# A change to a kernel

A Trainium2 kernel in Tile. Each change is traced through the code before it is run; then its result is given, and at the end why.

## The inputs

From the reference program:

~~~python
D_MODEL = 1024
BATCH = 1
SEQ = 2048
DEPTH = 1
HEAD_DIM = 64
N_Q_HEADS = 8
N_KV_HEADS = 2
Q_PER_KV = N_Q_HEADS // N_KV_HEADS
ATTN_WIDTH = N_Q_HEADS * HEAD_DIM
KV_WIDTH = N_KV_HEADS * HEAD_DIM
WINDOW = 128
ATTN_BLOCK = 128
ROPE_THETA = 10000.0
SSM_HEADS = 8
SSM_HEAD_DIM = 64
SSM_WIDTH = SSM_HEADS * SSM_HEAD_DIM
SSM_GROUPS = 2
HEADS_PER_GROUP = SSM_HEADS // SSM_GROUPS
D_STATE = 128
CONV_WIDTH = 4
CHUNK = 128
CONV_CH = SSM_WIDTH + 2 * SSM_GROUPS * D_STATE
MIX_WIDTH = ATTN_WIDTH + SSM_WIDTH
IN_PROJ = ATTN_WIDTH + 2 * KV_WIDTH + SSM_WIDTH + CONV_CH + SSM_HEADS
D_FF = -(-8 * D_MODEL // (3 * 256)) * 256
N_MOD = 6
EPS = 1e-6
kernel_name = "hymba_swa_sink_ssd_adaln_layer"
~~~

The reference program's inputs, by name, type and shape:

~~~text
x: float32 [1, 2048, 1024]
c: float32 [1, 1024]
positions: int32 [1, 2048]
w_ada: float32 [1, 1024, 6144]
b_ada: float32 [1, 6144]
norm1_w: float32 [1, 1024]
w_in: float32 [1, 1024, 2312]
conv_w: float32 [1, 4, 1024]
conv_b: float32 [1, 1024]
dt_bias: float32 [1, 8]
a_log: float32 [1, 8]
d_skip: float32 [1, 8]
attn_sinks: float32 [1, 8]
ssm_norm_w: float32 [1, 512]
w_out: float32 [1, 1024, 1024]
norm2_w: float32 [1, 1024]
w_gate_up: float32 [1, 1024, 5632]
w_down: float32 [1, 2816, 1024]
final_norm_w: float32 [1024]
~~~

## The kernel

This version passes the check below. Parts that the changes do not touch are left out, as marked.

~~~python
import math
from contextlib import ExitStack, nullcontext
import numpy as np
import concourse.bass as bass
import concourse.tile as tile
from concourse import mybir
from concourse.masks import make_identity
from concourse._compat import with_exitstack
F32 = mybir.dt.float32
F32R = mybir.dt.float32r
I32 = mybir.dt.int32
AF = mybir.ActivationFunctionType
ALU = mybir.AluOpType
P = 128
S = 2048
D = 1024
KT = D // P
T = 512
NB = S // T
NT = T // P
FF = 2816
NF = FF // P
G = 4
EPS = 1e-6
NEG = -1e30
RAW, SPLIT = 5, 6
TMP, M1, M2, M4 = 8, 3, 8, 4
MIX, RATIO_UP = 1.1, 0.64
HALF = 32
ROPE_THETA = 10000.0
# ... lines 31 to 33 left out
PI_IN = float(np.nextafter(np.float32(math.pi), np.float32(0)))
ROUND = 1.5 * 2.0 ** 23
@with_exitstack
def hymba_layer(ctx, tc, xT, crow, pos, wada, wadk, vecs, rows, wq, wkv, wz, wx, wo, wgu, wd4, wd2, outT):
    nc = tc.nc
    cst = ctx.enter_context(tc.tile_pool(name="cst", bufs=1))
    wt = ctx.enter_context(tc.tile_pool(name="wt", bufs=1))
    fw = ctx.enter_context(tc.tile_pool(name="fw", bufs=1))
    mixing, projecting, widening = ExitStack(), ExitStack(), ExitStack()
    sb = mixing.enter_context(tc.tile_pool(name="mix", bufs=1, side="right"))
    xp = widening.enter_context(tc.tile_pool(name="mxp", bufs=1))
    ip = projecting.enter_context(tc.tile_pool(name="inp", bufs=1, side="right"))
    pp = ctx.enter_context(tc.tile_pool(name="pp", bufs=1, space=bass.MemoryType.PSUM))
    dr = ctx.enter_context(tc.tile_pool(name="dr", bufs=1, space=bass.MemoryType.DRAM))
    def big(tag, bufs, dt=F32, pool=sb):
        return pool.tile([P, T], dt, name=tag, tag=tag, bufs=bufs)
    def pair(tag, bufs, dt=F32R, pool=sb):
        two = pool.tile([P, 2, T], dt, name=tag, tag=tag, bufs=bufs)
        return two[:, 0, :], two[:, 1, :]
    def bank(tag, bufs):
        return pp.tile([P, T], F32, name=tag, tag=tag, bufs=bufs)
    def dense():
        return bank("d", 4)
    def side_bank(i):
        return bank(("am", "at", "sm", "st")[i], 1)
    def tmp():
        return big("t", TMP, pool=fw)
    def sums(pool=fw):
        return big("acc", 1, pool=pool)
    class tiles:
        def __init__(self, pool, n1, n2, n4):
            self.pool, self.n1, self.n2, self.n4 = pool, n1, n2, n4
        def m1(self):
            return small([P, 2 * P], "m1", self.n1, pool=self.pool)
        def m2(self):
            return big("m2", self.n2, pool=self.pool)
        def m4(self):
            return self.pool.tile([P, 2, T], F32R, name="m4", tag="m4", bufs=self.n4)
    common, extra = tiles(sb, M1, M2, M4), tiles(xp, 3, 9, 4)
    def norm_bank():
        return dense()
    def small(shape, name, bufs=2, dt=F32, pool=sb):
        return pool.tile(shape, dt, name=name, tag=name, bufs=bufs)
    def const(shape, name, dt=F32, pool=sb):
        return pool.tile(shape, dt, name=name, tag=name, bufs=1)
# ... lines 79 to 90 left out
    ones = const([P, P], "ones", pool=cst)
# ... lines 92 to 103 left out
    for before in (amask[:, 0:P], amask[:, 2 * P:3 * P]):
# ... lines 105 to 116 left out
    def silu_c(i):
        cs, th = csil[:, i * T:(i + 1) * T], common.m2()
        nc.scalar.activation(th, cs, AF.Tanh, scale=0.5)
        nc.vector.scalar_tensor_tensor(cs, th, 1.0, cs, ALU.add, ALU.mult)
    def silu_columns():
        th = tmp()[:, 0:KT]
        nc.scalar.activation(th, ccol, AF.Tanh, scale=0.5)
        nc.vector.scalar_tensor_tensor(ccol, th, 1.0, ccol, ALU.add, ALU.mult)
    mod = const([P, 48], "mod", pool=cst)
    def ada(i, m):
        w = m().rearrange("p h t -> p (h t)").bitcast(F32)
        nc.sync.dma_start(w, wada[i])
        nc.vector.tensor_tensor_reduce(w, w, csil, 0.5, b_ada[:, i:i + 1], ALU.mult, ALU.add, mod[:, i:i + 1])
    def ada_loads(batch, ws):
        for w, src in zip(ws, wadk[batch]):
            nc.sync.dma_start(w.rearrange("p h t -> p (h t)"), src)
        return ws
    def ada_products(ws, out, ks):
        for k in ks:
            nc.tensor.matmul(out[0:1, :], ccol[:, k:k + 1], ws[k // 2][:, k % 2, :], start=k == 0, stop=k == KT - 1)
    def ada_columns(out, turned, d):
        line = tmp()[0:1, :]
        nc.scalar.copy(line, out[0:1, :])
        for j in range(4):
            nc.tensor.matmul(turned[:, 2 * j:2 * j + 2], line[:, j * P:(j + 1) * P], ones[0:1, 0:2], start=True, stop=True)
        got = turned[:, 0:8].rearrange("p (j k) -> p j k", k=2)[:, :, 0]
        for at, src in ((8 + d, got[:, 0:2]), (d, got[:, 2:4])):
            nc.vector.scalar_tensor_tensor(mod[:, at:at + 2], src, 0.5, b_ada[:, at:at + 2], ALU.mult, ALU.add)
        nc.vector.scalar_tensor_tensor(scl1[:, d:d + 2], mod[:, 8 + d:10 + d], 1.0, n1w[:, d:d + 2], ALU.add, ALU.mult)
    def ada_later(i):
        halves = [slice(0, T), slice(T, D)]
        ws = [big("aw", 2, pool=ip) for _ in halves]
        with tc.issue_after(last_fetched.ins):
            for w, hs in zip(ws, halves):
                nc.sync.dma_start(w, wada[i, :, hs])
        for _ in range(2):
            yield
        m, pt = mod[:, i:i + 1], small([P, 1], "part", 2, pool=ip)
        with tc.issue_after(first_done.ins):
            for w, hs, src, dst in zip(ws, halves, (b_ada[:, i:i + 1], pt), (pt, m)):
                nc.vector.tensor_tensor_reduce(w, w, csil[:, hs], 0.5, src, ALU.mult, ALU.add, dst)
        yield
# ... lines 159 to 165 left out
    def rope_tables(lo, hi):
        n = (hi - lo) * HALF
        def work():
            return common.m2()[:, 0:n]
# ... lines 170 to 174 left out
        for dst, turn in ((sin, 0.0), (cos, 0.25)):
# ... lines 176 to 181 left out
            nc.vector.scalar_tensor_tensor(r, k, -TWO_PI_3, r, ALU.mult, ALU.add)
            rope_tables.last = nc.vector.tensor_scalar(r, r, PI_IN, -PI_IN, ALU.min, ALU.max)
            angles.append((dst, r))
        for dst, r in angles:
            nc.scalar.activation(dst[:, lo:hi, :].rearrange("p t j -> p (t j)"), r, AF.Sin)
    def rsqrt(y, ms, n, eng=nc.vector, tag="rsq", pool=cst):
        scr = small([P, 3, n], tag, 1, pool=pool)
        a, b, xh = (scr[:, i, :] for i in range(3))
        nc.vector.tensor_scalar(a.bitcast(I32), ms.bitcast(I32), 1, None, ALU.logical_shift_right)
        nc.vector.tensor_scalar(y.bitcast(I32), a.bitcast(I32), -1.0, float(0x5F3759DF), ALU.mult, ALU.add)
        if eng is nc.gpsimd:
            eng.tensor_scalar(xh, ms, -0.5, 0.0, ALU.mult, ALU.add)
            for _ in range(3):
                eng.tensor_tensor(a, y, y, ALU.mult)
                eng.tensor_tensor(b, a, xh, ALU.mult)
                eng.tensor_scalar(a, b, 1.0, 1.5, ALU.mult, ALU.add)
                eng.tensor_tensor(y, a, y, ALU.mult)
            return
        for _ in range(3):
            nc.vector.tensor_tensor(a, y, y, ALU.mult)
            nc.vector.scalar_tensor_tensor(b, a, -0.5, ms, ALU.mult, ALU.mult)
            nc.vector.scalar_tensor_tensor(y, b, 1.5, y, ALU.add, ALU.mult)
    def split(x, into):
        hi, lo = into
        nc.scalar.activation(hi, x, AF.Copy)
        split.last = nc.vector.tensor_tensor(lo, x, hi.bitcast(F32), ALU.subtract)
        return hi, lo
    split_d = {}
    def weight(src, n, key, store, eng=nc.gpsimd):
        two = wt.tile([P, 2, 528], F32R, name="w", tag="w", bufs=SPLIT)
        hi, lo = two[:, 0, :n], two[:, 1, :n]
        if key in split_d:
            nc.sync.dma_start(two[:, :, :n].bitcast(F32), split_d[key])
            return hi, lo
        raw = wt.tile([P, 528], F32, name="raw", tag="raw", bufs=RAW)
        nc.sync.dma_start(raw[:, :n], src)
        nc.scalar.activation(hi, raw[:, :n], AF.Copy)
        eng.tensor_tensor(lo, raw[:, :n], hi.bitcast(F32), ALU.subtract)
        if store:
            split_d[key] = dr.tile([P, 2, n], F32, name="w_" + "_".join(str(k) for k in key))
            nc.sync.dma_start(split_d[key], two[:, :, :n].bitcast(F32))
        return hi, lo
    def mm3(out, ahi, alo, bhi, blo, first, last):
        nc.tensor.matmul(out, ahi, bhi, start=first, stop=False)
        nc.tensor.matmul(out, ahi, blo, start=False, stop=False)
        mm3.last = nc.tensor.matmul(out, alo, bhi, start=False, stop=last)
    def square_into(acc, x, first, eng=nc.gpsimd, tmp=tmp):
        if first:
            nc.scalar.activation(acc, x, AF.Square)
        else:
            sq = tmp()[:, 0:x.shape[1]]
            nc.scalar.activation(sq, x, AF.Square)
            eng.tensor_tensor(acc, acc, sq, ALU.add)
    def rstd(acc, eng=nc.vector, st=None):
        st, n = norm_bank() if st is None else st, acc.shape[1] // P
        for t in range(n):
            nc.tensor.matmul(st[:, 2 * t:2 * t + 2], acc[:, t * P:(t + 1) * P], ones[:, 0:2], start=True, stop=True)
        return root_of(st, n, eng)
    def root_of(st, n, eng=nc.vector):
        ms = small([P, NT], "ms", 1, pool=cst)[:, 0:n]
        nc.vector.tensor_scalar(ms, st[:, 0:2 * n].rearrange("p (t k) -> p t k", k=2)[:, :, 0], 1.0 / D, EPS,
                                ALU.mult, ALU.add)
        y = small([P, NT], "rstd", 5, pool=cst)[:, 0:n]
        rsqrt(y, ms, n, eng)
        return y
    def quick_root(st, n, pool):
        scr = small([P, 4, NT], "qr", 2, pool=pool)
        ms, root, y, a = (scr[:, i, 0:n] for i in range(4))
        nc.vector.tensor_scalar(ms, st[:, 0:2 * n].rearrange("p (t k) -> p t k", k=2)[:, :, 0], 1.0 / D, EPS,
                                ALU.mult, ALU.add)
        nc.scalar.activation(root, ms, AF.Sqrt)
        nc.vector.reciprocal(y, root)
        nc.vector.tensor_tensor(a, y, y, ALU.mult)
        nc.vector.scalar_tensor_tensor(a, a, -0.5, ms, ALU.mult, ALU.mult)
        nc.vector.scalar_tensor_tensor(y, a, 1.5, y, ALU.add, ALU.mult)
        return y
    def spread(y, eng=nc.vector, bc=None):
        dg, n = tmp(), y.shape[1]
        for t in range(n):
            spread.last = eng.tensor_scalar(dg[:, t * P:(t + 1) * P], ident, y[:, t:t + 1], 0.0, ALU.mult, ALU.add)
        bc = (norm_bank() if bc is None else bc)[:, 0:n * P]
        nc.tensor.matmul(bc, ones, dg[:, 0:n * P], start=True, stop=True)
        return bc
    def modulated(x, bc, scale, shift, into):
        h = tmp()
        nc.vector.scalar_tensor_tensor(h, x, scale, bc, ALU.mult, ALU.mult)
        hi, lo = into
        nc.scalar.activation(hi, h, AF.Identity, bias=shift)
        modulated.last = nc.vector.scalar_tensor_tensor(lo, h, shift, hi.bitcast(F32), ALU.add, ALU.subtract)
        return hi, lo
    def load_x(b, d):
        x = tmp()
        load_x.last = nc.sync.dma_start(x, xT[b, d])
        return x
    def halved(two):
        return two[:, 0, :], two[:, 1, :]
    taken = [0]
    def operand():
        group = taken[0] // 4 % 3
        taken[0] += 1
        return pair(f"hl{group}", 4, pool=xp if group == 2 else ip)
    def norm1(b, h):
        acc = sums()
        for d in range(KT):
            square_into(acc, load_x(b, d), d == 0)
        yield
        y = rstd(acc)
        yield
        bc = big("bc", 1, pool=xp)
        nc.scalar.copy(bc, spread(y))
        yield
        for d in range(KT):
            h.append(modulated(load_x(b, d), bc, scl1[:, d:d + 1], sh1[:, d:d + 1], operand()))
        yield
    q_d = [dr.tile([P, T], F32, name=f"q{t}") for t in range(S // P)]
    z_d = [dr.tile([P, T], F32, name=f"z{t}") for t in range(S // P)]
    kv_d = [dr.tile([P, 2 * P], F32, name=f"kv{t}") for t in range(S // P)]
    xs_d = [dr.tile([8, P, T], F32, name=f"xs{b}") for b in range(NB)]
    dt_of = {}
    def staged():
        return small([P, 256], "so", 6, pool=ip)
    def rope(dst, src, heads, gt, eng=nc.gpsimd):
        s4 = src.rearrange("p (h two j) -> p h two j", two=2, j=HALF)
        d4 = dst.rearrange("p (h two j) -> p h two j", two=2, j=HALF)
        tm = big("s", 3, pool=fw)[:, :heads * 64]
        t4 = tm.rearrange("p (h two j) -> p h two j", two=2, j=HALF)
        c = cos[:, gt, :].unsqueeze(1).broadcast_to([P, heads, HALF])
        s = sin[:, gt, :].unsqueeze(1).broadcast_to([P, heads, HALF])
        for i in range(2):
            nc.vector.tensor_tensor(d4[:, :, i, :], s4[:, :, i, :], c, ALU.mult)
            nc.vector.tensor_tensor(t4[:, :, i, :], s4[:, :, 1 - i, :], s, ALU.mult)
        for i, op in ((0, ALU.subtract), (1, ALU.add)):
            eng.tensor_tensor(d4[:, :, i, :], d4[:, :, i, :], t4[:, :, i, :], op)
    def tokens(b, h, name, srcs, n, toks, bank_of=lambda i: dense()):
        per = 2 if n == 256 else 1
        banks = [bank_of(i) for i in range(len(toks) // per)]
        plan = [(i, t, banks[i // per][:, i % per * n:i % per * n + n]) for i, t in enumerate(toks)]
        for kp in range(KT // 2):
            whi, wlo = weight(srcs[kp], 2 * n, (name, kp), b == (0 if name[0] == "z" else 1) and toks[-1] == NT - 1)
            for e in range(2):
                k, cs = 2 * kp + e, slice(e * n, (e + 1) * n)
                for i, t, out in plan:
                    ts = slice(t * P, (t + 1) * P)
                    mm3(out, h[k][0][:, ts], h[k][1][:, ts], whi[:, cs], wlo[:, cs],
                        k == 0 and i % per == 0, k == KT - 1 and i % per == per - 1)
            if kp < KT // 2 - 1 and (per == 2 or kp % 2):
                yield
        return [(t, out) for _, t, out in plan]
    def queries(b, h):
        yield from two_parts(b, h, "q", wq, lambda part, t, ps: query(b, part, t, ps))
    def query(b, part, t, ps):
        q = staged()
        rope(q, ps, 4, b * NT + t)
        nc.sync.dma_start(q_d[b * NT + t][:, part * 256:part * 256 + 256], q)
    def two_parts(b, h, name, src, done):
        store, banks = b == (0 if name == "z" else 1), [None, None]
        for kh in range(2):
            for part in range(2):
# ... lines 340 to 342 left out
                for kp in (2 * kh, 2 * kh + 1):
                    whi, wlo = weight(src[part][kp], 512, (f"{name}{part}", kp), store)
                    for e in range(2):
                        k, cs = 2 * kp + e, slice(e * 256, (e + 1) * 256)
                        for t, out in enumerate(outs):
                            ts = slice(t * P, (t + 1) * P)
                            mm3(out, h[k][0][:, ts], h[k][1][:, ts], whi[:, cs], wlo[:, cs],
                                k == 0 and t % 2 == 0, k == KT - 1 and t % 2 == 1)
                    if kp % 2 == 0:
                        yield
# ... lines 353 to 356 left out
    def first_columns(h):
        dt_of[0] = small([P, NT, 8], "dt", 3)
        qb, kb = [dense(), dense(), side_bank(2), side_bank(3)], [dense(), dense()]
        for k in range(KT):
            ws, e, ends = first_ws[k // 2], k % 2, (k == 0, k == KT - 1)
            cs, kvs = slice(e * 256, e * 256 + 256), slice(e * 264, e * 264 + 264)
            for t in range(NT):
                ts = slice(t * P, (t + 1) * P)
                for c in range(2):
                    mm3(qb[t][:, c * 256:c * 256 + 256], h[k][0][:, ts], h[k][1][:, ts], ws[c][0][:, cs], ws[c][1][:, cs],
# ... lines 367 to 377 left out
    def key_value(b, t, ps, eng=nc.gpsimd):
        kv = staged()
        rope(kv[:, 0:P], ps[:, 0:P], 2, b * NT + t, eng)
        nc.scalar.copy(kv[:, P:2 * P], ps[:, P:2 * P])
        nc.vector.tensor_tensor(dt_of[b][:, t, :], ps[:, 2 * P:2 * P + 8], dt_bias, ALU.add)
        nc.sync.dma_start(kv_d[b * NT + t], kv)
    def keys_values(b, h, halves=(0, 1), bank_of=lambda i: dense()):
        if b and 0 in halves:
            dt_of[b] = small([P, NT, 8], "dt", 3)
        for half in halves:
            for t, ps in (yield from tokens(b, h, "kv", wkv, 264, (2 * half, 2 * half + 1), bank_of)):
                key_value(b, t, ps)
            yield
# ... lines 391 to 415 left out
    def gated(b, h):
        def gate(part, t, ps):
            z, th = staged(), big("s", 3, pool=fw)[:, 0:256]
            nc.scalar.activation(th, ps, AF.Tanh, scale=0.5)
            nc.vector.scalar_tensor_tensor(z, th, 1.0, ps, ALU.add, ALU.mult)
            nc.sync.dma_start(z_d[b * NT + t][:, part * 256:part * 256 + 256], z)
        yield from two_parts(b, h, "z", wz, gate)
    spill = [dr.tile([8, P, T], F32, name=f"mix{b}") for b in range(NB)]
    mid = [dr.tile([8, P, T], F32, name=f"mid{b}") for b in range(NB)]
# ... lines 425 to 431 left out
        scr = tmp()
# ... lines 433 to 460 left out
    def bc64(v):
        return v.unsqueeze(2).broadcast_to([P, 8, 64])
    def by_head(x):
        return x.rearrange("p (h d) -> p h d", d=64)
# ... lines 465 to 482 left out
        def load(t):
            q, kv = m.m2(), m.m1()
            nc.sync.dma_start(kv, kv_d[b * NT + t])
            nc.sync.dma_start(q, q_d[b * NT + t])
            return q, kv
        held, nxt = None, load(0)
# ... lines 489 to 521 left out
    def load_values(kv, slot):
        v = kv[:, P:2 * P].rearrange("p (r d) -> p r d", d=64)
        vhi, vlo = (v_ring[:, at:at + 256].rearrange("p (r d) -> p r d", d=P)[:, :, 0:64]
                    for at in (slot * 192, (2 + slot) * 192))
        nc.scalar.copy(vhi, v)
        nc.gpsimd.tensor_tensor(vlo, v, vhi.bitcast(F32), ALU.subtract)
    def scores(m, st, qhi, qlo, slots, mask, pair_of):
        mx = st[:, 0, :]
        ns = len(slots)
        mask = mask.rearrange("p (s k) -> p s k", k=P)
        banks = [bank("am", 1), bank("at", 1)]
        for e in range(2):
            js = slice((2 * pair_of + e) * P, (2 * pair_of + e + 1) * P)
            for n, (q, h) in enumerate(((qhi, 0), (qhi, 1), (qlo, 0))):
                for r in range(2):
                    rs = slice(r * 64, (r + 1) * 64)
                    nc.tensor.matmul(banks[r][:, 2 * e * P:(2 * e + ns) * P], q[rs, js],
                                     k_ring[rs, h, 0:ns, :].rearrange("p s k -> p (s k)"), start=e == 0 and n == 0,
                                     stop=e == 1 and n == 2, skip_group_check=True)
        sms = []
        for e in range(2):
            sm = m.m2().rearrange("p (r s k) -> p r s k", r=2, k=P)
            for r in range(2):
                i = 2 * (2 * pair_of + e) + r
                sc = banks[r][:, 2 * e * P:(2 * e + ns) * P].rearrange("p (s k) -> p s k", k=P)
                nc.vector.tensor_tensor_reduce(sm[:, r, 0:ns, :], sc, mask, 1.0, sinks[:, i:i + 1],
                                               ALU.add, ALU.max, mx[:, i:i + 1])
            sms.append(sm)
        return sms
    def probabilities(st, sms, slots, pair_of):
        heads = range(4 * pair_of, 4 * pair_of + 4)
        mx, nm, den, es = (st[:, i, 4 * pair_of:4 * pair_of + 4] for i in range(4))
        ns = len(slots)
        nc.vector.tensor_scalar(nm, mx, -1.0, None, ALU.mult)
        nc.vector.tensor_tensor(es, sinks[:, 4 * pair_of:4 * pair_of + 4], nm, ALU.add)
        for e, i in enumerate(heads):
            sm = sms[i // 2][:, i % 2, 0:ns, :]
            nc.scalar.activation(sm, sm, AF.Exp, bias=nm[:, e:e + 1], accum_out=den[:, e:e + 1])
        nc.scalar.activation(es, es, AF.Exp)
        nc.vector.tensor_tensor(den, den, es, ALU.add)
        nc.vector.reciprocal(den, den)
        for e, i in enumerate(heads):
            sm = sms[i // 2][:, i % 2, 0:ns, :]
            nc.scalar.activation(sm, sm, AF.Copy, scale=den[:, e:e + 1])
    def transposed(sm, pT, ns, at):
        ps = bank(("am", "at")[at], 1)
        for s in range(ns):
            for r in range(2):
                nc.tensor.transpose(ps[:, (2 * s + r) * P:(2 * s + r + 1) * P], sm[:, r, s, :], ident)
        ps = ps[:, :2 * P * ns].rearrange("p (b k) -> p b k", k=P)
        hi, lo = (pT[i][:, 0:2 * ns, at, :] for i in range(2))
        nc.scalar.activation(hi, ps, AF.Copy)
        nc.vector.tensor_tensor(lo, ps, hi.bitcast(F32), ALU.subtract)
    def values(out, pT, slots, half):
        po = bank("am", 1)[:, 0:2 * P]
        for s, slot in enumerate(slots):
            for r in range(2):
                b = 2 * s + r
                vhi, vlo = (v_ring[:, at:at + P] for at in (slot * 192 + r * 64, (2 + slot) * 192 + r * 64))
                phi, plo = (pT[i][:, b].rearrange("p j q -> p (j q)") for i in range(2))
                mm3(po, vhi, vlo, phi, plo, b == 0, b == 2 * len(slots) - 1)
        nc.scalar.copy(out[:, half * 2 * P:(half + 1) * 2 * P], po)
    def ssds(b, stepping, m):
        def load(t):
            xl = m.m4().bitcast(F32).rearrange("p h t -> p (h t)").rearrange("p (c t) -> p c t", c=8)
            z, ts = m.m2(), slice(t * P, (t + 1) * P)
            nc.sync.dma_start(xl, xs_d[b][:, :, ts].rearrange("c p t -> p c t"))
            nc.sync.dma_start(z, z_d[b * NT + t])
            return [xl[:, c, :] for c in range(8)], z
# ... lines 591 to 595 left out
        def factors(t, g):
            hs, u = slice(4 * g, 4 * g + 4), m.m4()
            uhi, ulo = u[:, 0, :], u[:, 1, :]
            nc.vector.tensor_tensor(uhi.rearrange("p (h l) -> p h l", h=4), ub,
                                    ahi[:, t, hs].bitcast(F32).unsqueeze(2).broadcast_to([P, 4, P]), ALU.mult)
            nc.gpsimd.tensor_tensor(ulo.rearrange("p (h l) -> p h l", h=4), ub,
                                    alo[:, t, hs].unsqueeze(2).broadcast_to([P, 4, P]), ALU.mult)
            return uhi, ulo
        def decays(u, cbt):
            sg = bank("sm", 1)
            nc.tensor.matmul(sg, later_r, u[0], start=True, stop=False)
            nc.tensor.matmul(sg, later_r, u[1], start=False, stop=True)
            dm = m.m2()
            nc.scalar.activation(dm, sg, AF.Exp)
            d3 = dm.rearrange("p (h l) -> p h l", h=4)
            nc.vector.tensor_tensor(d3, d3, cbt.unsqueeze(1).broadcast_to([P, 4, P]), ALU.mult)
            return dm
        def turned(y, o, ts):
            ps = bank("st", 1)
            for c in range(4):
                nc.tensor.transpose(ps[:, c * P:(c + 1) * P], y[:, c * P:(c + 1) * P], ident)
            o3 = o.rearrange("p (c t) -> p c t", c=4)
            for c in range(4):
                nc.scalar.activation(o3[:, c, :], ps[:, c * P:(c + 1) * P], AF.Copy, scale=snw[:, c:c + 1])
            nc.sync.dma_start(dst[4:8, :, ts].rearrange("c p t -> p c t"), o3)
        for t in range(NT):
            ts = slice(t * P, (t + 1) * P)
            x, z = nxt
            ecs, edte, etot = (ex[:, i, t, :] for i in range(3))
            u = factors(t, 0)
            ps = bank("st", 1)
            for c in range(4):
                nc.tensor.transpose(ps[:, c * P:(c + 1) * P], x[c], ident)
            xdt, xsd, xdte = m.m2(), m.m2(), m.m2()
            nc.vector.tensor_tensor(by_head(xdt), by_head(ps), bc64(dt[:, t, :]), ALU.mult)
            nc.vector.tensor_tensor(by_head(xsd), by_head(ps), bc64(d_skip), ALU.mult)
            nc.gpsimd.tensor_tensor(by_head(xdte), by_head(xdt), bc64(edte), ALU.mult)
            ps = bank("sm", 1)
            for g in range(2):
                nc.tensor.matmul(ps[:, g * P:(g + 1) * P], x[4 + g], x[6 + g], start=True, stop=True)
            cbt = m.m1().rearrange("p (g l) -> p g l", g=2)
            nc.vector.tensor_tensor(cbt, ps[:, 0:2 * P].rearrange("p (g l) -> p g l", g=2),
                                    upper.unsqueeze(1).broadcast_to([P, 2, P]), ALU.mult)
            yield
            ps = bank("st", 1)
            for g in range(2):
                nc.tensor.transpose(ps[:, g * P:(g + 1) * P], x[4 + g], ident)
            btok = m.m1()
            nc.scalar.copy(btok, ps[:, 0:2 * P])
            ms = [decays(u, cbt[:, 0, :])]
            u = factors(t, 1)
            yield
            if out:
                turned(*out)
                yield
            ms.append(decays(u, cbt[:, 1, :]))
            if t + 1 < NT:
                nxt = load(t + 1)
            old = carry["state"]
            if old is not None:
                y = m.m2()
                yo = bank("st", 1)
                for g in range(2):
                    nc.tensor.matmul(yo[:, g * 256:(g + 1) * 256], x[6 + g], old[:, g * 256:(g + 1) * 256],
                                     start=True, stop=True)
                nc.vector.tensor_tensor(by_head(y), by_head(yo), bc64(ecs), ALU.mult)
                nc.gpsimd.tensor_tensor(y, y, xsd, ALU.add)
            else:
                y = xsd
            yield
            st = bank("st", 1)
            for g in range(2):
                nc.tensor.matmul(st[:, g * 256:(g + 1) * 256], btok[:, g * P:(g + 1) * P],
                                 xdte[:, g * 256:(g + 1) * 256], start=True, stop=True)
            new = big("state", 2)
            if old is not None:
                nc.gpsimd.tensor_tensor(by_head(new), by_head(old), bc64(etot), ALU.mult)
                nc.vector.tensor_tensor(new, new, st, ALU.add)
            else:
                nc.vector.tensor_copy(new, st)
            carry["state"] = new
            yield
            yd = bank("sm", 1)
            for h in range(8):
                nc.tensor.matmul(yd[:, h * 64:(h + 1) * 64], ms[h // 4][:, h % 4 * P:(h % 4 + 1) * P],
                                 xdt[:, h * 64:(h + 1) * 64], start=True, stop=True)
            nc.vector.tensor_tensor(y, y, yd, ALU.add)
            nc.vector.scalar_tensor_tensor(y, y, 0.5, z, ALU.mult, ALU.mult)
            ss = small([P, 2], "ss", 1)
            o = m.m2()
            for g in range(2):
                nc.scalar.activation(o[:, g * 256:(g + 1) * 256], y[:, g * 256:(g + 1) * 256], AF.Square,
                                     accum_out=ss[:, g:g + 1])
            nc.vector.tensor_scalar(ss, ss, 1.0 / 256, EPS, ALU.mult, ALU.add)
            rs = small([P, 2], "rs", 2)
            rsqrt(rs, ss, 2, nc.gpsimd, "rss", sb)
            for g in range(2):
                gs = slice(g * 256, (g + 1) * 256)
                nc.scalar.activation(y[:, gs], y[:, gs], AF.Copy, scale=rs[:, g:g + 1])
            out = (y, o, ts)
            yield
        yield
        turned(*out)
        yield
    def mixed(b, mix, cs, into):
        for c in cs:
            m = tmp()
            nc.sync.dma_start(m, spill[b][c])
            mix.append(split(m, into(c)))
    def out_proj(b, y_of, mix, bank_of, acc, norm=None, each=lambda c: None):
        for c in range(KT):
            ps = bank_of(c)
            for half in range(2):
# ... lines 709 to 711 left out
                for i in range(4):
                    k = 4 * half + i
                    ws = slice(i * P, (i + 1) * P)
                    mm3(ps, whi[:, ws], wlo[:, ws], mix[k][0], mix[k][1], k == 0, k == KT - 1)
            x = tmp()
            nc.sync.dma_start(x, xT[b, c])
            nc.vector.scalar_tensor_tensor(x, ps, gate1[:, c:c + 1], x, ALU.mult, ALU.add)
            nc.sync.dma_start(mid[b][c], x)
            square_into(acc, x, c == 0)
            each(c)
            yield
        def root():
            y_of[b] = rstd(acc, st=norm and norm())
        if norm is None:
            pending.append([4 if b else 9, root])
        else:
            for _ in range(2):
                yield
            root()
        yield
    act_d = [dr.tile([NF, 2, P, T], F32, name=f"act{s}") for s in range(2)]
    flip = [0]
    def lower(lo, x, hi):
        flip[0] += 1
        eng = nc.vector if flip[0] % 2 else nc.gpsimd
        eng.tensor_tensor(lo, x, hi.bitcast(F32), ALU.subtract)
    def halves(x, eng):
        two = wt.tile([P, 2, 528], F32R, name="w", tag="w", bufs=SPLIT)
        hi, lo = two[:, 0, 0:T], two[:, 1, 0:T]
        nc.scalar.activation(hi, x, AF.Copy)
        eng.tensor_tensor(lo, x, hi.bitcast(F32), ALU.subtract)
        return hi, lo
    def load_w(src):
        raw = wt.tile([P, 528], F32, name="raw", tag="raw", bufs=RAW)[:, 0:T]
        nc.sync.dma_start(raw, src)
        return raw
    def operand_tiles(ops, pool, names):
        for n in names:
            ops[n] = [pair("b", 4 * len(names), pool=pool) for _ in range(4)]
    def scaled(s, k, bc, which):
        h = {}
        for i, j in which:
            d = k + 4 * i
            x = h[i, j] = tmp()
            scaled.last = nc.sync.dma_start(x, mid[2 * s + j][d])
            nc.vector.scalar_tensor_tensor(x, x, scl2[:, d:d + 1], bc[j], ALU.mult, ALU.mult)
        return h
    def shifted(into, x, sh):
        hi, lo = into
        nc.scalar.activation(hi, x, AF.Identity, bias=sh)
        nc.vector.scalar_tensor_tensor(lo, x, sh, hi.bitcast(F32), ALU.add, ALU.subtract)
    def kept(into, x, eng=nc.gpsimd):
        hi, lo = into
        nc.scalar.activation(hi, x, AF.Copy)
        eng.tensor_tensor(lo, x, hi.bitcast(F32), ALU.subtract)
    def shift_of(k, i):
        return sh2[:, k + 4 * i:k + 4 * i + 1]
    def operands_first(s, ops, bc):
        for k in range(4):
            h = scaled(s, k, bc, ((0, 0), (1, 0)))
            shifted(ops["b11"][k], h[0, 0], shift_of(k, 0))
            shifted(ops["b21"][k], h[1, 0], shift_of(k, 1))
            yield
    def operands_between(s, ops, bc):
        for k in range(4):
            h = scaled(s, k, bc, ((0, 0), (0, 1)))
            nc.vector.tensor_tensor(h[0, 1], h[0, 1], h[0, 0], ALU.subtract)
            kept(ops["t1"][k], h[0, 1])
            yield
    raw_d = [[dr.tile([P, T], F32, name=f"raw_{n}{k}") for n in ("b22", "t3", "t2", "t4")] for k in range(4)]
    def sums_ahead(s, bc):
        for k in range(4):
            h = scaled(s, k, bc, ((1, 1), (0, 1), (0, 0), (1, 0)))
            t3, t2, t4 = h[0, 1], h[0, 0], h[1, 0]
            nc.vector.scalar_tensor_tensor(t3, h[1, 1], dsh[:, k:k + 1], h[0, 1], ALU.add, ALU.subtract)
            nc.vector.scalar_tensor_tensor(t2, h[0, 0], shift_of(k, 0), t3, ALU.add, ALU.add)
            nc.vector.scalar_tensor_tensor(t4, h[1, 0], shift_of(k, 1), t2, ALU.add, ALU.subtract)
            for to, x in zip(raw_d[k], (h[1, 1], t3, t2, t4)):
                nc.sync.dma_start(to, x)
            yield
    def operands_kept(ops):
        for k in range(4):
            got = []
            for n, src in zip(("t2", "t3", "b22", "t4"), (2, 1, 0, 3)):
                x = tmp()
                scaled.last = nc.sync.dma_start(x, raw_d[k][src])
                got.append((n, x))
            for n, x in got:
                if n == "b22":
                    shifted(ops[n][k], x, shift_of(k, 1))
                else:
                    kept(ops[n][k], x, nc.vector if n == "t2" else nc.gpsimd)
    def operands_last(s, ops, bc):
        for k in range(4):
            h = scaled(s, k, bc, ((1, 1), (0, 1), (0, 0), (1, 0)))
            shifted(ops["b22"][k], h[1, 1], shift_of(k, 1))
            t3, t1, t2, t4 = h[1, 1], h[0, 1], h[0, 0], h[1, 0]
# ... lines 809 to 818 left out
    def product(out, a, b, first, ks=range(4)):
        for k in ks:
            ks = slice(k * P, (k + 1) * P)
            ahi, alo = a[0][:, ks], a[1][:, ks]
            bhi, blo = b[k]
            nc.tensor.matmul(out, ahi, bhi, start=first and k == 0, stop=False, skip_group_check=True)
            nc.tensor.matmul(out, ahi, blo, start=False, stop=False, skip_group_check=True)
            mm3.last = nc.tensor.matmul(out, alo, bhi, start=False, stop=k == 3, skip_group_check=True)
    def quad(s, f, ops, banks, fresh, behind):
        with tc.issue_after(scaled.last.ins) if behind else nullcontext():
            a11, a21, a22, a12 = (load_w(wgu[f, u, half]) for u, half in ((0, 0), (1, 0), (1, 1), (0, 1)))
        w11 = halves(a11, nc.vector)
# ... lines 831 to 842 left out
        u2, u3, c22 = tmp(), tmp(), tmp()
        product(pa, w11, ops["b11"], True)
        nc.scalar.activation(u2, pa, AF.Copy)
        yield
# ... lines 847 to 850 left out
        yield
        product(pc, ws1, ops["t1"], True)
        nc.scalar.activation(c22, pc, AF.Copy)
        yield
        turns = ((pb, ws2, "t2", True), (pd, ws3, "t3", True), (pc, ws4, "b22", False), (pa, w22, "t4", True))
        if fresh:
            for k in range(4):
# ... lines 858 to 861 left out
        def turn(i):
            if not fresh:
                out, w, name, new = turns[i]
                product(out, w, ops[name], new)
# ... lines 866 to 878 left out
        yield
        turn(3)
        nc.vector.tensor_tensor(u3, u3, pa, ALU.add)
        nc.vector.tensor_tensor(g1, g1, u3, ALU.mult)
        nc.sync.dma_start(act_d[s][f, 0], g1)
        yield
    finish_of = {}
    acts_ahead = {}
    def acts(b, g, dn):
        got = []
        for i in range(G if g < 5 else NF - 5 * G):
            a = tmp()
            nc.sync.dma_start(a, act_d[b // 2][g * G + i, b % 2])
            hi, lo = pair("a", 8, pool=dn)
            nc.scalar.activation(hi, a, AF.Copy)
            lower(lo, a, hi)
            got.append((hi, lo))
        return got
    def down(b, dn, x_pool):
        x2 = []
        if b == NB - 1:
            first_root = small([P, 1], "first_root", 1, pool=x_pool)
        def residual():
            c = len(x2)
            x2.append(big("s", 3, pool=fw) if c < 3 and b == 0 else big("x2", 8, pool=x_pool))
            nc.sync.dma_start(x2[c], mid[b][c])
        order = (0, 1, 2, 3, 4, 5) if b == NB - 1 else (0, 1, 5, 2, 3, 4)
        for at_group, g in enumerate(order):
            n = G if g < 5 else NF - 5 * G
            act = acts_ahead.pop((b, g)) if (b, g) in acts_ahead else acts(b, g, dn)
            def next_tokens():
                if at_group < 5:
                    to = b, order[at_group + 1]
                elif b % 2 == 0:
                    to = b + 1, 0
                else:
                    return
                acts_ahead[to] = acts(*to, dn)
            acc = sums() if at_group == 5 and b < NB - 1 else None
            def columns(c, ts, w, at, sq=None):
                ps = dense()[:, ts]
                for i in range(n):
                    wc = slice(at + i * P, at + (i + 1) * P)
                    hi, lo = act[i]
                    mm3(ps, w[0][:, wc], w[1][:, wc], hi[:, ts], lo[:, ts], i == 0, i == n - 1)
                x = x2[c][:, ts]
                nc.vector.scalar_tensor_tensor(x, ps, gate2[:, c:c + 1], x, ALU.mult, ALU.add)
                if sq is not None and b < NB - 1:
                    square_into(sq[:, ts], x, c == 0, nc.gpsimd, tmp)
                elif sq is not None:
                    n2, m = big("s", 3, pool=fw)[:, 0:x.shape[1]], x.shape[1] // P
                    nc.scalar.activation(n2, x, AF.Square)
                    for t in range(m):
                        nc.tensor.matmul(sq[:, 2 * t:2 * t + 2], n2[:, t * P:(t + 1) * P], ones[:, 0:2],
                                         start=c == 0 and t == 0, stop=c == KT - 1 and t == m - 1,
                                         skip_group_check=True)
            def final(ts, acc, last=False):
                y = rstd(acc[:, ts], st=side_bank(2)) if b < NB - 1 else quick_root(acc, ts.stop // P - ts.start // P, x_pool)
                if b < NB - 1:
                    yield
                bc = spread(y, bc=side_bank(2 if last else 3))
                if b == NB - 1:
                    yield
                for d in range(KT):
                    x, o = x2[d][:, ts], tmp()[:, ts]
                    nc.vector.scalar_tensor_tensor(o, x, fw_[:, d:d + 1], bc, ALU.mult, ALU.mult)
                    (nc.scalar if last and d % 2 else nc.sync).dma_start(outT[b, d][:, ts], o)
                    if b == NB - 1:
                        yield
                yield
            whole = slice(0, T)
            if g < 5:
                for c in range(KT):
                    if at_group == 0:
                        residual()
                    if at_group == 3 and c == 0 and b == NB - 1:
                        nc.scalar.activation(first_root, act[0][0][:, 0:1].bitcast(F32), AF.Sqrt, scale=0.0)
                    columns(c, whole, halves(load_w(wd4[g, c]), nc.gpsimd if c % 2 else nc.vector), 0, acc)
                    if at_group == 0 and c in (0, 2):
                        norm_of_block_before(b)
                    if c == 3:
                        next_tokens()
                    yield
                if acc is not None:
                    finish_of[b] = final(whole, acc)
                continue
            ws = [halves(load_w(wd2[c]), nc.gpsimd if c % 2 else nc.vector) for c in range(4)]
            if b < NB - 1:
                for c in range(KT):
                    columns(c, whole, ws[c // 2], c % 2 * n * P)
                    if c == 3:
                        next_tokens()
                    yield
                continue
            with tc.manual_schedule(engines={mybir.EngineType.DVE}):
                ends = []
                for part, ts in enumerate((slice(0, T // 2), slice(T // 2, T))):
                    acc = side_bank(part)
                    ends.append(final(ts, acc, part == 1))
                    for c in range(KT):
                        columns(c, ts, ws[c // 2], c % 2 * n * P, acc)
                        if part and c == 2:
                            next(ends[0])
                        yield
                for i in range(KT // 2):
                    next(ends[0])
                next(ends[1])
                drain(ends[0])
                drain(ends[1])
    def norm_of_block_before(b):
        if b - 1 in finish_of:
            with tc.issue_after(mm3.last.ins):
                next(finish_of[b - 1], None)
    def drain(side):
        for _ in side:
            pass
    def opening():
        acc, h, x0 = tmp(), [], []
        for d in range(KT):
            x = extra.m2()
            x0.append(x)
            nc.sync.dma_start(x, xT[0, d])
        nc.vector.tensor_copy(posf, posi)
        silu_columns()
        for i in range(2):
            silu_c(i)
        for d in range(KT):
            square_into(acc, x0[d], d == 0, nc.vector)
        def fetched(kp):
            raws = [wt.tile([P, 528], F32, name="raw", tag="raw", bufs=RAW)[:, 0:n] for n in (T, T, 528)]
            for raw, src in zip(raws, (wq[0][kp], wq[1][kp], wkv[kp])):
                fetched.last = nc.sync.dma_start(raw, src)
            return raws
        def rows_of(d, tile):
            got = [tile().rearrange("p h t -> p (h t)").bitcast(F32) for _ in range(2)]
            for w, i in zip(got, (8 + d, d)):
                nc.sync.dma_start(w, wada[i])
            return got
        def reduced(i, w):
            nc.vector.tensor_tensor_reduce(w, w, csil, 0.5, b_ada[:, i:i + 1], ALU.mult, ALU.add, mod[:, i:i + 1])
        def scale_of(d):
            nc.vector.scalar_tensor_tensor(scl1[:, d:d + 1], mod[:, 8 + d:9 + d], 1.0, n1w[:, d:d + 1],
                                           ALU.add, ALU.mult)
        def vectors(d, rows):
            reduced(8 + d, rows[0])
            reduced(d, rows[1])
            scale_of(d)
        def pair_ready(kp, raws):
            ds, ws, xs = (2 * kp, 2 * kp + 1), [], []
            for raw in raws:
                two = wt.tile([P, 2, 528], F32R, name="w", tag="w", bufs=SPLIT)
                ws.append((two[:, 0, 0:raw.shape[1]], two[:, 1, 0:raw.shape[1]]))
            for i in range(2):
                nc.scalar.activation(ws[i][0], raws[i], AF.Copy)
            for d in ds:
                x = tmp()
                nc.vector.scalar_tensor_tensor(x, x0[d], scl1[:, d:d + 1], bc, ALU.mult, ALU.mult)
                h.append(operand())
                nc.scalar.activation(h[d][0], x, AF.Identity, bias=sh1[:, d:d + 1])
                xs.append(x)
            nc.scalar.activation(ws[2][0], raws[2], AF.Copy)
            for i, d in enumerate(ds):
                nc.vector.tensor_tensor(ws[i][1], raws[i], ws[i][0].bitcast(F32), ALU.subtract)
                nc.vector.scalar_tensor_tensor(h[d][1], xs[i], sh1[:, d:d + 1], h[d][0].bitcast(F32), ALU.add, ALU.subtract)
            nc.gpsimd.tensor_tensor(ws[2][1], raws[2], ws[2][0].bitcast(F32), ALU.subtract)
            first_ws.append(ws)
        rows0, rows1 = rows_of(0, common.m4), rows_of(1, common.m4)
        raws = [fetched(0)]
        spare = []
        for _ in range(4):
            taken[0] += 1
            spare.append(ip.tile([P, 2, T], F32R, name="hl0", tag="hl0", bufs=4).bitcast(F32))
        first = ada_loads(0, spare)
        rows4, rows5 = rows_of(4, extra.m4), rows_of(5, extra.m4)
        reduced(8, rows0[0])
        st, line = side_bank(1), side_bank(0)
        for t in range(NT):
            nc.tensor.matmul(st[:, 2 * t:2 * t + 2], acc[:, t * P:(t + 1) * P], ones[:, 0:2], start=True, stop=True)
        reduced(0, rows0[1])
        scale_of(0)
        bc = spread(root_of(st, NT), bc=side_bank(1))
        ada_products(first, line, range(8))
        vectors(1, rows1)
# ... lines 1062 to 1067 left out
        vectors(5, rows5)
        ada_columns(line, side_bank(0), 2)
        next(main)
        pair_ready(1, raws[1])
# ... lines 1072 to 1083 left out
        rope_tables(0, NT)
        return h, main, fetched.last
    first_ws = []
    with tc.manual_schedule(engines={mybir.EngineType.PE, mybir.EngineType.DVE, mybir.EngineType.SP,
                                     mybir.EngineType.Activation}):
        h, main, last_fetched = opening()
        first_done = rope_tables.last
    nc.scalar.activation(neg_a, a_log, AF.Exp)
    nc.vector.tensor_scalar(neg_a, neg_a, -1.0, None, ALU.mult)
    nc.vector.tensor_scalar(vec[:, 72:112], vec[:, 72:112], 0.5, None, ALU.mult)
    def rest_of_ada():
        for i in (*range(16, 24), *range(32, 40), *range(24, 32), *range(40, 48)):
            yield from ada_later(i)
            if i == 39:
                nc.vector.scalar_tensor_tensor(scl2, mod[:, 32:40], 1.0, n2w, ALU.add, ALU.mult)
            if i == 31:
                nc.vector.tensor_tensor(dsh, sh2[:, 4:8], sh2[:, 0:4], ALU.subtract)
        nc.vector.tensor_scalar(gate2, gate2, 0.5, None, ALU.mult)
# ... lines 1102 to 1115 left out
    def beside(main, ratio):
        for i, _ in enumerate(main):
            yield i
            tick(ratio)
    def run(main, ratio):
        drain(beside(main, ratio))
    def finish(last):
        while last in sides:
            if next(sides[0], sides) is sides:
                sides.pop(0)
    def both(*gens):
        live = list(gens)
        while live:
            for g in list(live):
                if next(g, g) is g:
                    live.remove(g)
                else:
                    yield
    stepping = {}
    def prepared(b):
        stepping[b] = steps(b)
        next(stepping[b])
    def norm_ahead(b, at):
        h = []
        g = norm1(b, h)
        next(g)
        pending.extend([[n, lambda: next(g)] for n in at])
        return h
    def take(g, n):
        for _ in range(n):
            next(g)
    with tc.manual_schedule(engines={mybir.EngineType.PE}):
# ... lines 1148 to 1198 left out
        bp = early.enter_context(tc.tile_pool(name="b0", bufs=1, reuse_waits="tile"))
# ... lines 1200 to 1220 left out
    def quads(s, ops, banks, behind, before_last=None):
        for f in range(NF):
            if before_last and f == NF - 1:
                before_last()
            yield from quad(s, f, ops, banks(f), f == 0, f == behind)
    bp = early.enter_context(tc.tile_pool(name="b0l", bufs=1, reuse_waits="tile"))
# ... lines 1227 to 1236 left out
    op = outputs.enter_context(tc.tile_pool(name="op", bufs=1, side="right", reuse_waits="tile"))
    mixes, ops = {2: [], 3: []}, {}
    def output(b, each=lambda c: None):
        yield from out_proj(b, y_of, mixes[b], lambda c: side_bank(c % 2), sums(op), lambda: side_bank(2), each)
    def loaded(b, c):
        mixed(b, mixes[b], (c,), lambda c: pair("mo", 11, pool=op))
    def first_output():
        for c in range(KT):
            loaded(2, c)
            if c % 2:
                yield
        yield from output(2, lambda c: loaded(3, c - 5) if c > 4 else None)
    def second_output():
        for c in range(3, KT):
            loaded(3, c)
            if c % 2:
                yield
        yield from output(3)
    def first_operands():
        bc = big("bc", 1, pool=op)
        nc.scalar.copy(bc, spread(y_of[2], bc=side_bank(3)))
        yield from operands_first(1, ops, [bc])
    def last_operands():
        bcs = [spread(y_of[2 + j], bc=side_bank(j)) for j in range(2)]
        yield from operands_last(1, ops, bcs)
# ... lines 1262 to 1264 left out
    dn = ctx.enter_context(tc.tile_pool(name="dn", bufs=1, reuse_waits="tile"))
    with tc.tile_pool(name="b1", bufs=1, reuse_waits="tile") as bp, ExitStack() as late:
        operand_tiles(ops, bp, ("b11", "b21"))
        sides.extend([second_output(), first_operands()])
        last = None
        for b in range(2):
            for _ in beside(down(b, dn, dn), 0.3 if last else 0.55):
                if not sides and last is None:
                    outputs.close()
                    bp = late.enter_context(tc.tile_pool(name="b1l", bufs=1, reuse_waits="tile"))
# ... lines 1275 to 1278 left out
        def next_acts():
            acts_ahead[2, 0] = acts(2, 0, dn)
# ... lines 1281 to 1284 left out
    x3 = ctx.enter_context(tc.tile_pool(name="x3", bufs=1, reuse_waits="tile"))
    drain(down(3, dn, x3))
_OUTS = [((1, S, D), "float32")]
# ... lines 1288 to 1306 left out
    def moving(m, n):
        return m.reshape(4, 2, P, -1, n).transpose(3, 0, 2, 1, 4).reshape(-1, 4, P, 2 * n)
# ... lines 1309 to 1311 left out
    def chunks(m, n):
        return m.reshape(2, 4, P, n, P).transpose(3, 0, 2, 1, 4).reshape(n, 2, P, 512)
# ... lines 1314 to 1323 left out
def build(nc, arrays):
    args = [nc.dram_tensor(f"in_{n}_dram", v.shape, mybir.dt.from_np(v.dtype), kind="ExternalInput").ap()
            for n, v in arrays.items()]
    out = nc.dram_tensor("out_0_dram", (NB, KT, P, T), F32, kind="ExternalOutput").ap()
    with tile.TileContext(nc, schedule_with_timeline_sim=True) as tc:
        hymba_layer(tc, *args, out)
def kernel(**inputs):
    import concourse.bacc as _bacc
    from concourse.bass_utils import run_bass_kernel_spmd as _run
    arrays = _layout(**{k: np.asarray(v) for k, v in inputs.items()})
    nc = _bacc.Bacc("TRN2", target_bir_lowering=False, num_devices=1, dynamic_dma_scratch_size=1024)
    build(nc, arrays)
    r = _run(nc, [{f"in_{n}_dram": v for n, v in arrays.items()}], core_ids=[0])
    got = r.results[0]["out_0_dram"]
    return np.ascontiguousarray(got.transpose(0, 3, 1, 2)).reshape(1, S, D)
~~~

## The check

Each version is built for the chip and then run in the instruction-level simulator with its race detector on. The run must end, and the outputs must be finite and agree with the reference within bounds. A version can fail by a data race, a semaphore race, a deadlock, NaN or inf, wrong values, a read of memory that it has not written, or a refusal by the build. The simulator fills memory that was never written with NaN and refuses most reads of bytes that still belong to an earlier tile. Tile gives a tile its slot at its first write; tiles of one tag take their slots in the order in which the code first writes them, while other ready work may be reordered; a deadlock over slots is found when the kernel is built. The race detector takes semaphore waits and drains, with what follows from them, as order. Queue order serves between TensorE's matmuls and transposes, except in the row-tile case below; on another engine it does not order a compute instruction's write after an earlier compute instruction's read, whatever the distance. It also counts as data races, when nothing orders them, two engines on one PSUM bank and 32-partition quadrant, reads included; two matmuls from different row tiles of one tiling mode into one bank and quadrant; and two Pool instructions in which different Q7 cores both read or both write the same 16 partitions, the cores being counted from each operand's start partition. A wait on an engine's compute instruction covers its earlier compute instructions. Most reads of SBUF or PSUM bytes last written under another tensor's name are refused, padding included.

## Change 1, to the kernel above

~~~diff
--- before.py
+++ after.py
@@ -244,11 +244,10 @@
         y = small([P, NT], "rstd", 5, pool=cst)[:, 0:n]
         rsqrt(y, ms, n, eng)
         return y
-    def quick_root(st, n, pool):
-        scr = small([P, 4, NT], "qr", 2, pool=pool)
-        ms, root, y, a = (scr[:, i, 0:n] for i in range(4))
-        nc.vector.tensor_scalar(ms, st[:, 0:2 * n].rearrange("p (t k) -> p t k", k=2)[:, :, 0], 1.0 / D, EPS,
-                                ALU.mult, ALU.add)
+    def quick_root(total, pool):
+        scr = small([P, 4, T // 2], "qr", 1, pool=pool)
+        ms, root, y, a = (scr[:, i, :] for i in range(4))
+        nc.vector.tensor_scalar(ms, total, 1.0 / D, EPS, ALU.mult, ALU.add)
         nc.scalar.activation(root, ms, AF.Sqrt)
         nc.vector.reciprocal(y, root)
         nc.vector.tensor_tensor(a, y, y, ALU.mult)
@@ -645,16 +644,16 @@
             ms = [decays(u, cbt[:, 0, :])]
             u = factors(t, 1)
             yield
-            if out:
-                turned(*out)
-                yield
             ms.append(decays(u, cbt[:, 1, :]))
             if t + 1 < NT:
                 nxt = load(t + 1)
+            if out:
+                yield
+                turned(*out)
             old = carry["state"]
             if old is not None:
                 y = m.m2()
-                yo = bank("st", 1)
+                yo = bank("sm", 1)
                 for g in range(2):
                     nc.tensor.matmul(yo[:, g * 256:(g + 1) * 256], x[6 + g], old[:, g * 256:(g + 1) * 256],
                                      start=True, stop=True)
@@ -915,7 +914,7 @@
                     return
                 acts_ahead[to] = acts(*to, dn)
             acc = sums() if at_group == 5 and b < NB - 1 else None
-            def columns(c, ts, w, at, sq=None):
+            def columns(c, ts, w, at, sq=None, kept_sq=None):
                 ps = dense()[:, ts]
                 for i in range(n):
                     wc = slice(at + i * P, at + (i + 1) * P)
@@ -927,17 +926,23 @@
                     square_into(sq[:, ts], x, c == 0, nc.gpsimd, tmp)
                 elif sq is not None:
                     n2, m = big("s", 3, pool=fw)[:, 0:x.shape[1]], x.shape[1] // P
+                    if c == 0:
+                        nc.scalar.activation(kept_sq, x, AF.Square)
+                        return
                     nc.scalar.activation(n2, x, AF.Square)
-                    for t in range(m):
-                        nc.tensor.matmul(sq[:, 2 * t:2 * t + 2], n2[:, t * P:(t + 1) * P], ones[:, 0:2],
-                                         start=c == 0 and t == 0, stop=c == KT - 1 and t == m - 1,
-                                         skip_group_check=True)
+                    if c < KT - 2:
+                        nc.gpsimd.tensor_tensor(kept_sq, kept_sq, n2, ALU.add)
+                        return
+                    summed = (kept_sq, n2) if c == KT - 2 else (n2,)
+                    for x2_ in summed:
+                        nc.tensor.matmul(sq[:, 0:x.shape[1]], ones, x2_, start=x2_ is kept_sq, stop=c == KT - 1)
             def final(ts, acc, last=False):
-                y = rstd(acc[:, ts], st=side_bank(2)) if b < NB - 1 else quick_root(acc, ts.stop // P - ts.start // P, x_pool)
                 if b < NB - 1:
+                    y = rstd(acc[:, ts], st=side_bank(2))
                     yield
-                bc = spread(y, bc=side_bank(2 if last else 3))
-                if b == NB - 1:
+                    bc = spread(y, bc=side_bank(2 if last else 3))
+                else:
+                    bc = quick_root(acc[:, 0:T // 2], x_pool)
                     yield
                 for d in range(KT):
                     x, o = x2[d][:, ts], tmp()[:, ts]
@@ -975,8 +980,9 @@
                 for part, ts in enumerate((slice(0, T // 2), slice(T // 2, T))):
                     acc = side_bank(part)
                     ends.append(final(ts, acc, part == 1))
+                    kept_sq = small([P, T // 2], "kept_sq", 2, pool=x_pool)
                     for c in range(KT):
-                        columns(c, ts, ws[c // 2], c % 2 * n * P, acc)
+                        columns(c, ts, ws[c // 2], c % 2 * n * P, acc, kept_sq)
                         if part and c == 2:
                             next(ends[0])
                         yield
~~~

### Trace

1. The diff, hunk by hunk.
   - `quick_root(total, pool)`: tag `qr` goes from `[P, 4, NT]` with two slots to `[P, 4, T // 2]` with one. It now works on 256 columns and returns `y`, a slice of that tile.
   - `ssds`, `turned`: moved behind the second `decays` and `load(t + 1)`. It touches bank `st` and tags `m2`, `m4`.
   - `ssds`, `yo`: bank `st` becomes bank `sm`.
   - `columns`: new argument `kept_sq`. Squares for c = 0..5 are summed in SBUF, then two matmuls at c = 6 and one at c = 7 go into `sq[:, 0:256]`.
   - `final`: for the last block `spread` disappears, and `bc` is what `quick_root` returns.
   - Caller: `kept_sq` is a new tag with two slots of `[P, 256]` in `x_pool`.

2. `quick_root` values. Both operands of `ones` by `x2_` are F32: `ones` is `[P, P]` and `x2_` is `[P, 256]`. The product gives every output partition the sum over the 128 input partitions, so `total` is already broadcast and needs no `spread`. `tensor_scalar` takes one PSUM input and writes SBUF. The square root, the reciprocal and one Newton step then stay in `scr`. The Trainium skill's PSUM page allows a VectorE instruction one tensor input from PSUM, and there is one. This closes.

3. Accumulation in `columns`, by hand for part 0.
   - c = 0: ScalarE writes `kept_sq`, then returns. `n2` is never written, so it takes no slot.
   - c = 3: ScalarE writes `n2`, and GpSimd adds it to `kept_sq`. All operands are SBUF.
   - c = 6: `summed = (kept_sq, n2)`. The first matmul has `start=True` because `x2_ is kept_sq` is the same object; the second has `start=False`.
   - c = 7: `(n2,)`, with `start=False, stop=True`.
   That counts 6 squares in `kept_sq`, plus c = 6 and c = 7: eight in all. The bank is `am` for part 0 and `at` for part 1, with one group in each, so no other `first_mm` clears its bits midway. The sum is complete before `quick_root` reads it, because Tile orders the read after the matmuls. No fault here.

4. Does `kept_sq` run out of slots? Part 0 takes slot 0 and part 1 takes slot 1, and no third tile exists. Closed by the count 2. Growth in `x_pool` is 4096 bytes for `qr` and 2048 for `kept_sq`, less the old small tile. The total cannot be formed, since `cst` contents are left out. The pools open then include 32 KiB of `x2` (16 KiB each in `dn` and `x3`), 32 KiB of `a`, about 35 KiB of `wt` and 24 KiB of `fw`, far from 208 KiB, so no sign of overflow.

5. `ssds`, bank order. `sm` is now used by the `cbt` products, `sg`, `sg`, `yo`, `yd`. Each is read out by an instruction written before the next first write: `yo` by `nc.vector.tensor_tensor(by_head(y), by_head(yo), ...)`, before `yd`. `st` goes x transposes, `btok` transposes, `turned`, then the state product, each with its evacuation in between. Banks close.

6. `ssds`, `m2` slots: does holding `y` and `o` of the previous trip longer exceed `M2 = 8`? At t = 2, live before `turned`: z(2), xdt, xsd, xdte, dm for g = 0, y and o of trip 1, dm for g = 1. That is eight. `nxt = load(3)` then asks for a ninth for z(3). That load can wait until `turned`'s transposes read `y`; those are PE instructions that need nothing from z(3), so there is no visible cycle for the load alone. How `m` is shared with `attentions` is left out, so whether further holders make a cycle cannot be settled. This stays a possible fault only.

7. The `qr` slot. Earlier, `bc` was a PSUM bank (`side_bank(3)` for part 0, `side_bank(2)` for part 1), and the `qr` tile died once `spread` had read `y`. Now `bc` is the `qr` tile itself, read by all eight of
   `nc.vector.scalar_tensor_tensor(o, x, fw_[:, d:d + 1], bc, ALU.mult, ALU.mult)`.
   Question: is the first tile finished with before the second is first written?

   The caller's order, with part 0 as `ends[0]` and part 1 as `ends[1]`:
   - part 1, c = 2: `next(ends[0])` runs `quick_root` and stops at the `yield` behind it. Tile qr#0 takes the only slot.
   - after the c loop: `for i in range(KT // 2): next(ends[0])` is four steps, d = 0, 1, 2, 3, each ending at the `yield` inside the loop.
   - `next(ends[1])`: `quick_root` again. Its first instruction `nc.vector.tensor_scalar(ms, total, 1.0 / D, EPS, ALU.mult, ALU.add)` is the first write of qr#1.
   - `drain(ends[0])`: d = 4, 5, 6, 7, four more DVE reads of qr#0.
   - `drain(ends[1])`.

8. Can that be resolved by reordering? The block stands in `with tc.manual_schedule(engines={mybir.EngineType.DVE}):`, and both the write of qr#1 and the reads of qr#0 are `nc.vector`. The DVE therefore keeps the written order: qr#1's write precedes reads d = 4..7 of qr#0. A tile's release depends on all its accessors, so qr#0 is released only after d = 7. With `bufs` 1, qr#1 has no slot until then:
   - the write of qr#1 waits for qr#0's release;
   - the release waits for the reads d = 4..7;
   - those reads stand behind the write in the DVE's fixed order.
   That is a cycle. Two slots would have held both tiles, as the old tag did, but the diff lowers the count to 1.

9. Could the generator steps be counted wrongly? For b = NB - 1 `final` has one `yield` after `quick_root`, one after each d, and one at the end. Step 1 is at c = 2, and steps 2 to 5 cover d = 0..3. So d = 4..7 remain when `next(ends[1])` runs. `ends` and the `with` are reached by `drain(down(3, dn, x3))`, with b = 3 = NB - 1, so the path is always taken.

10. Remaining neighbour: with `spread` removed, the last block's own `final` no longer takes `side_bank(2)` and `side_bank(3)`; block 2's `final`, run there by `norm_of_block_before`, still uses them. For b < NB - 1, `rstd` and `spread` keep their lines and their order.

11. Weighing. The `qr` cycle holds on every schedule, since the DVE order is fixed and the slot count is one. The `m2` pressure in step 6 is only possible, and it too would show as a wait over slots. Sums and banks close. The forecast is that the build stops on a deadlock over the `qr` slot in the last block.

Verdict before the run: it deadlocks (chance of passing: 4 in 100).

### Result

The version deadlocked.

~~~text
DeadlockException: Deadlock detected!
Tile qr_22131 (needed by I-22132, InstTensorScalarPtr from kernel.py::250) is waiting for a slot of tag 'qr' (without tag= or offset=, a tile's tag is its name) of pool 'x3' (bufs=1); all of that tag's slots are held by qr_22056.
If the tiles on a line above must be live at the same time, raise bufs= for their tag or give some of them another tag.
  line 1341, in kernel: build(nc, arrays)
  line 1334, in build: with tile.TileContext(nc, schedule_with_timeline_sim=True) as tc:
~~~

## Trying a fix

Steps 7 and 8 found this fault. The refused `qr_22131` is part 1's tile, first written by I-22132 at line 250; the holder `qr_22056` is part 0's, in pool `x3` with bufs=1. Both must live together, so the tag needs its second slot back.

~~~diff
--- before.py
+++ after.py
@@ -246,5 +246,5 @@
         return y
     def quick_root(total, pool):
-        scr = small([P, 4, T // 2], "qr", 1, pool=pool)
+        scr = small([P, 4, T // 2], "qr", 2, pool=pool)
         ms, root, y, a = (scr[:, i, :] for i in range(4))
         nc.vector.tensor_scalar(ms, total, 1.0 / D, EPS, ALU.mult, ALU.add)
~~~

Only two `qr` tiles are ever made, one per part, so two slots remove the wait. The second costs 4096 bytes per partition in `x3`, bringing `qr` and `kept_sq` to 10240 beside 16 KiB of `x2`; the printed pools leave ample room. What the deadlock could still hide is a race or a wrong value in the new sums or the reordered `ssds`, but the trace's walk over sums and banks finds none, so passing is likely. Chance of passing: 92 in 100.

The patched version passed the check.

The run confirms that two slots end the wait and that the sums stay within the bounds in the simulator; the patched version was not run on a chip. The patch cures the fault and adds no ordering: it gives up 4096 bytes per partition and keeps every part of the change but the lowered slot count. The `ssds` reordering passed only together with the rest, so no run proves that hunk alone.

## Why change 1 failed

The deciding rule is Tile's: a tile's slot is freed only after all its accessors, and an engine under `manual_schedule` keeps the written order, so a later read cannot overtake the write that waits for it. Before the change these lines were protected twice: the tag had two slots, and the tile was last read in `spread`, ahead of the outputs.

On a chip. The build stops while the instructions are being ordered, so no program exists and nothing reaches a chip.

The trace in hindsight. Steps 7 and 8 decided it, and the count in step 9 holds. One detail is false: step 1 says that the moved `turned` touches tag `m4`, but the printed `turned` uses bank `st` and the tiles `y` and `o`, which come from `m.m2()`; nothing in the forecast rests on that.

Step 6 left a doubt over a ninth `m2` tile, with `attentions` and parts of `ssds` left out. The patched version keeps those `ssds` lines and builds, so no deadlock over `m2` follows from them. Step 4's space total was partial because `cst` is partly unprinted; the patched version, with 4096 bytes more for `qr`, fits. Its pass also settles the sums of step 3 for the simulator.

To carry over. When a change makes a helper return a slice of its own pool tile, in place of a result copied elsewhere, recount how many such tiles are live at once in the caller's interleaved order. On an engine whose order a manual schedule keeps, a new tile's first write must not stand ahead of that engine's remaining reads of the tile whose slot it needs.
